# Spatial-bias setup of the gMLP mixer: layer-norm shift and spatial bias folded through a ones matmul and a per-partition column

A Trainium2 kernel in Tile, reviewed for correctness before it was run.

## The reference

~~~python
import jax, jax.numpy as jnp
from jax import lax
import numpy as np
D_MODEL = 1024
BATCH = 1
SEQ = 2048
DEPTH = 1
N_MIXERS = 4
HEAD_DIM = 64
FOX_HEADS = D_MODEL // HEAD_DIM
SB_HEADS = D_MODEL // HEAD_DIM
Q_BLOCK = 128
GM_CHUNK = 128
GM_WIDTH = D_MODEL
GM_GROUPS = 8
GM_GROUP_DIM = GM_WIDTH // GM_GROUPS
CONV_WIDTH = 31
FFN_HIDDEN = -(-8 * D_MODEL // (3 * 256)) * 256
DN_ALPHA = (2.0 * DEPTH) ** 0.25
DN_BETA = (8.0 * DEPTH) ** -0.25
N_GM = (DEPTH + 3) // N_MIXERS
N_FOX = (DEPTH + 2) // N_MIXERS
N_SB = (DEPTH + 1) // N_MIXERS
N_CV = DEPTH // N_MIXERS
LN_EPS = 1e-5
NEG_INF = -1e30
kernel_name = "hybrid_interleaved_gmlp_fox_stickbreak_conformer"
def _layer_norm(x, g, b):
    xf = x.astype(jnp.float32)
    mu = jnp.mean(xf, axis=-1, keepdims=True)
    xc = xf - mu
    var = jnp.mean(xc * xc, axis=-1, keepdims=True)
    return (xc * lax.rsqrt(var + LN_EPS) * g + b).astype(x.dtype)
def _gmlp_mixer(h, w_in, b_in, ln_g, ln_b, w_s, b_s, w_out):
    B, S, _ = h.shape
    z = jax.nn.gelu(h @ w_in + b_in, approximate=False)
    u, v = jnp.split(z, 2, axis=-1)
    v = _layer_norm(v, ln_g, ln_b)
    nc = S // GM_CHUNK
    v5 = v.reshape(B, nc, GM_CHUNK, GM_GROUPS, GM_GROUP_DIM)
    causal = jnp.tril(jnp.ones((GM_CHUNK, GM_CHUNK), dtype=w_s.dtype))
    w_m = w_s * causal
    sv = jnp.einsum('gts,bnsgc->bntgc', w_m, v5) + b_s.T[None, None, :, :, None]
    y = u * sv.reshape(B, S, GM_WIDTH)
    return y @ w_out
def _fox_mixer(h, w_in, b_f, w_out):
    B, S, D = h.shape
    H = FOX_HEADS
    scale = HEAD_DIM ** -0.5
    proj = h @ w_in
    q, k, v, f_logit = jnp.split(proj, [D, 2 * D, 3 * D], axis=-1)
    to_heads = lambda t: t.reshape(B, S, H, HEAD_DIM).transpose(0, 2, 1, 3)
    q, k, v = to_heads(q), to_heads(k), to_heads(v)
    log_f = jax.nn.log_sigmoid((f_logit + b_f).astype(jnp.float32))
    F = jnp.cumsum(log_f, axis=1).transpose(0, 2, 1)
    nb = S // Q_BLOCK
    kpos = jnp.arange(S)
    qb = q.reshape(B, H, nb, Q_BLOCK, HEAD_DIM).transpose(2, 0, 1, 3, 4)
    Fb = F.reshape(B, H, nb, Q_BLOCK).transpose(2, 0, 1, 3)
    pb = kpos.reshape(nb, Q_BLOCK)
    def block(args):
        q_blk, F_blk, q_pos = args
        s = jnp.einsum('bhqd,bhkd->bhqk', q_blk, k).astype(jnp.float32) * scale
        s = s + F_blk[..., None] - F[:, :, None, :]
        s = jnp.where(kpos[None, :] <= q_pos[:, None], s, NEG_INF)
        p = jax.nn.softmax(s, axis=-1).astype(v.dtype)
        return jnp.einsum('bhqk,bhkd->bhqd', p, v)
    o = lax.map(block, (qb, Fb, pb))
    o = o.transpose(1, 0, 3, 2, 4).reshape(B, S, D)
    return o @ w_out
def _stick_breaking_mixer(h, w_in, w_out):
    B, S, D = h.shape
    H = SB_HEADS
    scale = HEAD_DIM ** -0.5
    q, k, v = jnp.split(h @ w_in, 3, axis=-1)
    to_heads = lambda t: t.reshape(B, S, H, HEAD_DIM).transpose(0, 2, 1, 3)
    q, k, v = to_heads(q), to_heads(k), to_heads(v)
    nb = S // Q_BLOCK
    kpos = jnp.arange(S)
    qb = q.reshape(B, H, nb, Q_BLOCK, HEAD_DIM).transpose(2, 0, 1, 3, 4)
    pb = kpos.reshape(nb, Q_BLOCK)
    def block(args):
        q_blk, q_pos = args
        z = jnp.einsum('bhqd,bhkd->bhqk', q_blk, k).astype(jnp.float32) * scale
        mask = kpos[None, :] < q_pos[:, None]
        log_beta = jax.nn.log_sigmoid(z)
        log_1m = jnp.where(mask, jax.nn.log_sigmoid(-z), 0.0)
        rest = lax.cumsum(log_1m, axis=3, reverse=True) - log_1m
        a = jnp.where(mask, jnp.exp(log_beta + rest), 0.0).astype(v.dtype)
        return jnp.einsum('bhqk,bhkd->bhqd', a, v)
    o = lax.map(block, (qb, pb))
    o = o.transpose(1, 0, 3, 2, 4).reshape(B, S, D)
    return o @ w_out
def _conformer_conv_mixer(h, w_in, b_in, dw, dw_b, ln_g, ln_b, w_out, b_out):
    D = h.shape[-1]
    a, g = jnp.split(h @ w_in + b_in, 2, axis=-1)
    y = a * jax.nn.sigmoid(g)
    y = lax.conv_general_dilated(
        y, dw[:, None, :], window_strides=(1,), padding=[(CONV_WIDTH - 1, 0)],
        dimension_numbers=('NWC', 'WIO', 'NWC'), feature_group_count=D) + dw_b
    y = jax.nn.silu(_layer_norm(y, ln_g, ln_b))
    return y @ w_out + b_out
def _swiglu(h, w_in, w_out):
    g, u = jnp.split(h @ w_in, 2, axis=-1)
    return (jax.nn.silu(g) * u) @ w_out
def setup_inputs(seed: int = 0) -> dict:
    key = jax.random.key(seed)
    ks = iter(jax.random.split(key, 40))
    D = D_MODEL
    f32 = jnp.float32
    nrm = lambda shape, s: jax.random.normal(next(ks), shape, f32) * s
    gain = lambda shape: 1.0 + nrm(shape, 0.02)
    return {
        "x": nrm((BATCH, SEQ, D), 1.0),
        "c": nrm((BATCH, D), 1.0),
        "mod_w": nrm((DEPTH, D, 6 * D), 0.1 * D ** -0.5),
        "mod_b": nrm((DEPTH, 6 * D), 0.01),
        "ln1_g": gain((DEPTH, D)),
        "ln1_b": nrm((DEPTH, D), 0.02),
        "ln2_g": gain((DEPTH, D)),
        "ln2_b": nrm((DEPTH, D), 0.02),
        "ffn_w_in": nrm((DEPTH, D, 2 * FFN_HIDDEN), D ** -0.5),
        "ffn_w_out": nrm((DEPTH, FFN_HIDDEN, D), FFN_HIDDEN ** -0.5 * DN_BETA),
        "gm_w_in": nrm((N_GM, D, 2 * GM_WIDTH), D ** -0.5),
        "gm_b_in": nrm((N_GM, 2 * GM_WIDTH), 0.02),
        "gm_ln_g": gain((N_GM, GM_WIDTH)),
        "gm_ln_b": nrm((N_GM, GM_WIDTH), 0.02),
        "gm_w_s": nrm((N_GM, GM_GROUPS, GM_CHUNK, GM_CHUNK), 0.5 * GM_CHUNK ** -0.5),
        "gm_b_s": gain((N_GM, GM_GROUPS, GM_CHUNK)),
        "gm_w_out": nrm((N_GM, GM_WIDTH, D), GM_WIDTH ** -0.5 * DN_BETA),
        "fox_w_in": nrm((N_FOX, D, 3 * D + FOX_HEADS), D ** -0.5),
        "fox_b_f": jax.random.uniform(next(ks), (N_FOX, FOX_HEADS), f32, 1.0, 4.0),
        "fox_w_out": nrm((N_FOX, D, D), D ** -0.5 * DN_BETA),
        "sb_w_in": nrm((N_SB, D, 3 * D), D ** -0.5),
        "sb_w_out": nrm((N_SB, D, D), D ** -0.5 * DN_BETA),
        "cv_w_in": nrm((N_CV, D, 2 * D), D ** -0.5),
        "cv_b_in": nrm((N_CV, 2 * D), 0.02),
        "cv_dw": nrm((N_CV, CONV_WIDTH, D), CONV_WIDTH ** -0.5),
        "cv_dw_b": nrm((N_CV, D), 0.02),
        "cv_ln_g": gain((N_CV, D)),
        "cv_ln_b": nrm((N_CV, D), 0.02),
        "cv_w_out": nrm((N_CV, D, D), D ** -0.5 * DN_BETA),
        "cv_b_out": nrm((N_CV, D), 0.02),
    }
def reference(x, c, mod_w, mod_b, ln1_g, ln1_b, ln2_g, ln2_b, ffn_w_in, ffn_w_out,
              gm_w_in, gm_b_in, gm_ln_g, gm_ln_b, gm_w_s, gm_b_s, gm_w_out,
              fox_w_in, fox_b_f, fox_w_out,
              sb_w_in, sb_w_out,
              cv_w_in, cv_b_in, cv_dw, cv_dw_b, cv_ln_g, cv_ln_b, cv_w_out, cv_b_out):
    c_act = jax.nn.silu(c)
    for l in range(DEPTH):
        m, j = l % N_MIXERS, l // N_MIXERS
        mod = c_act @ mod_w[l] + mod_b[l]
        sh1, sc1, g1, sh2, sc2, g2 = [t[:, None, :] for t in jnp.split(mod, 6, axis=-1)]
        h = x * (1.0 + sc1) + sh1
        if m == 0:
            y = _gmlp_mixer(h, gm_w_in[j], gm_b_in[j], gm_ln_g[j], gm_ln_b[j],
                            gm_w_s[j], gm_b_s[j], gm_w_out[j])
        elif m == 1:
            y = _fox_mixer(h, fox_w_in[j], fox_b_f[j], fox_w_out[j])
        elif m == 2:
            y = _stick_breaking_mixer(h, sb_w_in[j], sb_w_out[j])
        else:
            y = _conformer_conv_mixer(h, cv_w_in[j], cv_b_in[j], cv_dw[j], cv_dw_b[j],
                                      cv_ln_g[j], cv_ln_b[j], cv_w_out[j], cv_b_out[j])
        x = _layer_norm(DN_ALPHA * x + (1.0 + g1) * y, ln1_g[l], ln1_b[l])
        h = x * (1.0 + sc2) + sh2
        y = _swiglu(h, ffn_w_in[l], ffn_w_out[l])
        x = _layer_norm(DN_ALPHA * x + (1.0 + g2) * y, ln2_g[l], ln2_b[l])
    return x
_first_inputs = setup_inputs
def setup_inputs(seed=0):
    import zlib
    import numpy as np
    out = dict(_first_inputs(seed))
    spreads = {}
    factors = {'mod_b': 6.272,
     'ln1_g': 2.766,
     'ln2_g': 7.476,
     'ln2_b': 7.857,
     'gm_b_in': 7.957,
     'gm_ln_g': 60.575,
     'gm_ln_b': 59.057,
     'gm_b_s': 22.36,
     'ln1_b': 6.089}
    for name, (base, spread) in spreads.items():
        noise = np.random.default_rng([zlib.crc32(name.encode()), seed]).standard_normal(out[name].shape)
        drawn = base * np.exp(spread * noise) if base else spread * noise
        out[name] = __import__('jax').numpy.asarray(drawn.astype(out[name].dtype))
    for name, factor in factors.items():
        out[name] = (out[name] * factor).astype(out[name].dtype)
    return out
_narrow_inputs = setup_inputs
def setup_inputs(seed=0):
    out = dict(_narrow_inputs(seed))
    wider = {'ln2_g': 3.07, 'ln2_b': 3.07, 'gm_ln_g': 4.04, 'gm_ln_b': 4.01, 'gm_b_s': 3.67}
    for name, times in wider.items():
        mean = out[name].mean()
        out[name] = (mean + times * (out[name] - mean)).astype(out[name].dtype)
    return out
_drawn_inputs = setup_inputs
def setup_inputs(seed=0):
    import zlib
    import numpy as np
    out = dict(_drawn_inputs(seed))
    spreads = {}
    factors = {}
    for name, (base, spread) in spreads.items():
        noise = np.random.default_rng([zlib.crc32(name.encode()), seed]).standard_normal(out[name].shape)
        drawn = base * np.exp(spread * noise) if base else spread * noise
        out[name] = __import__('jax').numpy.asarray(drawn.astype(out[name].dtype))
    for name, factor in factors.items():
        out[name] = (out[name] * factor).astype(out[name].dtype)
    return out
~~~

## The kernel before

This version passed the check below.

~~~python
from contextlib import ExitStack
import concourse.bass as bass
import concourse.tile as tile
from concourse import mybir
from concourse.masks import make_identity
from concourse._compat import with_exitstack
F32 = mybir.dt.float32
F32R = mybir.dt.float32r
AF = mybir.ActivationFunctionType
ALU = mybir.AluOpType
P = 128
D = 1024
S = 2048
TB = 512
NB = S // TB
NT = TB // P
ND = D // P
NK = ND // 2
NP = 11
ALPHA = 2.0 ** 0.25
EPS = 1e-5
A_OF = {1: "A11", 2: "A12", 3: "S4", 4: "A22", 5: "S1", 6: "S2", 7: "S3"}
B_OF = {1: "B11", 2: "B21", 3: "B22", 4: "T4", 5: "T1", 6: "T2", 7: "T3"}
A_AT = {n: i for i, n in enumerate(("A11", "A12", "A22", "S1", "S2", "S3", "S4"))}
@with_exitstack
def gmlp_swiglu_layer(
    ctx: ExitStack,
    tc: tile.TileContext,
    inp_x, xT, c, modwT, modb,
    wv, wu, wo, wf, wd,
    ws, bs, cols, bv, lnb, ln1g, ln1b, ln2g, ln2b,
    out,
):
    nc = tc.nc
    const = ctx.enter_context(tc.tile_pool(name="const", bufs=1))
    small = ctx.enter_context(tc.tile_pool(name="small", bufs=4))
    psum = ctx.enter_context(tc.tile_pool(name="psum", bufs=8, space=bass.MemoryType.PSUM))
    dram = ctx.enter_context(tc.tile_pool(name="dram", bufs=1, space=bass.MemoryType.DRAM))
    for side, pad in (("left", 416), ("right", 480)):
        pads = ctx.enter_context(tc.tile_pool(name=f"pad_{side}", bufs=1, side=side))
        nc.vector.memset(pads.tile([P, pad // 4], F32, name=f"pad_{side}"), 0.0)
    ROW, HALF, UNIT = ([P, D], F32), ([P, 512], F32), ([P, 2, 512], F32R)
    cur, n = {}, [0]
    def phase(side, **tags):
        st = ExitStack()
        for tag, (bufs, kind) in tags.items():
            n[0] += 1
            p = st.enter_context(tc.tile_pool(name=f"{tag}{n[0]}", bufs=bufs, side=side, reuse_waits="tile"))
            cur[tag] = (p, kind)
        return st
    def new(tag, name, kind=None):
        p, (shape, dt) = cur[tag][0], kind or cur[tag][1]
        return p.tile(shape, dt, tag=tag, name=name)
    lo, hi = slice(0, 512), slice(512, 1024)
    def add(o, a, b):
        nc.vector.tensor_tensor(out=o, in0=a, in1=b, op=ALU.add)
    def sub(o, a, b):
        nc.gpsimd.tensor_tensor(out=o, in0=a, in1=b, op=ALU.subtract)
    def bank(name):
        return psum.tile([P, 512], F32, tag="ps", name=name)
    def parts(src, name, tag):
        o = new(tag, name, UNIT)
        nc.scalar.copy(out=o[:, 0, :], in_=src)
        nc.vector.tensor_tensor(out=o[:, 1, :], in0=src, in1=o[:, 0, :].bitcast(F32), op=ALU.subtract)
        return o
    HL = ((0, 0), (0, 1), (1, 0))
    ident = const.tile([P, P], F32, name="ident")
    make_identity(nc, ident)
    ones = const.tile([P, P], F32, name="ones")
    nc.vector.memset(ones, 1.0)
    mhalf = const.tile([P, 1], F32, name="mhalf")
    nc.gpsimd.memset(mhalf, -0.5)
    modc = const.tile([P, 48], F32, name="modc")
    modbc = const.tile([P, 48], F32, name="modbc")
    nc.gpsimd.dma_start(out=modbc, in_=modb)
    colc = const.tile([P, 2 * ND], F32, name="colc")
    nc.gpsimd.dma_start(out=colc, in_=cols)
    def mod_col(k, d, plus, tag="lt"):
        j = k * ND + d
        w = new(tag, f"modw{j}")
        nc.sync.dma_start(out=w, in_=modwT[j])
        nc.vector.scalar_tensor_tensor(
            out=w, in0=w, scalar=1.0, in1=env["cact"], op0=ALU.mult, op1=ALU.mult,
            accum_out=modc[:, j : j + 1],
        )
        nc.vector.tensor_scalar(
            modc[:, j : j + 1], modc[:, j : j + 1], modbc[:, j : j + 1], plus, ALU.add, ALU.add
        )
        return modc[:, j : j + 1]
    def mod_of(to, k, d, plus, tag="lt"):
        def make():
            to[d] = mod_col(k, d, plus, tag)
        return make
    def bcast(vec, name, tag="late"):
        t = new(tag, name)
        nc.sync.dma_start(out=t, in_=vec.partition_broadcast(P))
        return t
    def spread(k, name, tag="late"):
        line = dram.tile([ND, P], F32, name=f"{name}_line")
        nc.sync.dma_start(out=line.rearrange("d p -> p d"), in_=modc[:, k * ND : (k + 1) * ND])
        t = new(tag, name)
        nc.sync.dma_start(out=t, in_=line.rearrange("d p -> (d p)").partition_broadcast(P))
        return t
    def bn(r, st, q):
        nc.vector.bn_stats(out=st[:, q, :], in_=r[:, q * 512 : (q + 1) * 512])
    def norm_of(st, name):
        mv = small.tile([P, 2], F32, tag="mv", name=f"{name}_mv")
        nc.vector.bn_aggr(out=mv, in_=st)
        ve = small.tile([P, 1], F32, tag="ve", name=f"{name}_ve")
        nc.vector.tensor_scalar(ve, mv[:, 1:2], EPS, None, ALU.add)
        rs = small.tile([P, 1], F32, tag="rs", name=f"{name}_rs")
        nc.gpsimd.tensor_tensor(out=rs, in0=ve, in1=mhalf, op=ALU.pow)
        nw = small.tile([P, 1], F32, tag="nw", name=f"{name}_nw")
        nc.vector.scalar_tensor_tensor(out=nw, in0=rs, scalar=ve, in1=rs, op0=ALU.mult, op1=ALU.mult)
        nc.vector.tensor_scalar(nw, nw, -0.5, 1.5, ALU.mult, ALU.add)
        nc.vector.tensor_tensor(out=rs, in0=rs, in1=nw, op=ALU.mult)
        return mv[:, 0:1], rs
    def normalise(r, st, name):
        mu, rs = norm_of(st, name)
        nm = small.tile([P, 1], F32, tag="nm", name=f"{name}_nm")
        nc.vector.scalar_tensor_tensor(out=nm, in0=mu, scalar=-1.0, in1=rs, op0=ALU.mult, op1=ALU.mult)
        nc.scalar.activation(r, r, AF.Identity, bias=nm, scale=rs)
    def norms_of(sts, name):
        m = len(sts)
        def sm(tag, shape):
            return small.tile([P, *shape], F32, tag=f"{tag}{m}", name=f"{name}_{tag}")
        mv = sm("mvs", [m, 2])
        for t in range(m):
            nc.vector.bn_aggr(out=mv[:, t, :], in_=sts[t])
        ve, rs, nw, nm = (sm(tag, [m]) for tag in ("ves", "rss", "nws", "nms"))
        nc.vector.tensor_scalar(ve, mv[:, :, 1], EPS, None, ALU.add)
        nc.gpsimd.tensor_tensor(out=rs, in0=ve, in1=mhalf.broadcast_to([P, m]), op=ALU.pow)
        nc.vector.tensor_tensor(out=nw, in0=rs, in1=rs, op=ALU.mult)
        nc.vector.tensor_tensor(out=nw, in0=nw, in1=ve, op=ALU.mult)
        nc.vector.tensor_scalar(nw, nw, -0.5, 1.5, ALU.mult, ALU.add)
        nc.vector.tensor_tensor(out=rs, in0=rs, in1=nw, op=ALU.mult)
        nc.vector.scalar_tensor_tensor(out=nm, in0=mv[:, :, 0], scalar=-1.0, in1=rs, op0=ALU.mult, op1=ALU.mult)
        return [(mv[:, t, 0:1], rs[:, t : t + 1], nm[:, t : t + 1]) for t in range(m)]
    def stats_tile(name, groups=2):
        return small.tile([P, groups, 6], F32, tag=f"st{groups}", name=f"{name}_st", bufs=20 if groups == 2 else 1)
    def ahead(makers, depth=2):
        made = [m() for m in makers[:depth]]
        def results():
            for i in range(len(makers)):
                if i + depth < len(makers):
                    made.append(makers[i + depth]())
                yield made[i]
        return results()
    x1d = [dram.tile([TB, D], F32, name=f"x1d{b}") for b in range(NB)]
    hop = [[[dram.tile([P, 2, TB], F32, name=f"hop{o}_{k}_{sb}") for sb in range(2)] for k in range(NK)] for o in range(7)]
    hraw = [[[dram.tile([P, TB], F32, name=f"hraw{q}_{k}_{sb}") for sb in range(2)] for k in range(NK)] for q in range(2)]
    aop = [[[dram.tile([P, TB], F32, name=f"aop{o}_{k}_{sb}") for sb in range(2)] for k in range(NP)] for o in range(7)]
    def start():
        cact = new("bc", "cact")
        nc.sync.dma_start(out=cact, in_=c.partition_broadcast(P))
        nc.scalar.activation(cact, cact, AF.Silu)
        env["cact"] = cact
    sh1, sc1, g1, sh2, sc2, g2 = ([None] * ND for _ in range(6))
    env = {}
    def setup_spatial():
        wm = new("bc", "wm")
        nc.sync.dma_start(out=wm, in_=ws)
        wm3 = wm.rearrange("s (g t) -> s g t", t=P)
        nc.gpsimd.affine_select(
            out=wm3, in_=wm3,
            pattern=[[0, 8], [1, P]], compare_op=ALU.is_ge, fill=0.0, base=0, channel_multiplier=-1,
        )
        lb = new("lt", "lnb_bc")
        nc.sync.dma_start(out=lb, in_=lnb.partition_broadcast(P))
        bsr = new("lt", "bs_row")
        nc.sync.dma_start(out=bsr[0:1, :], in_=bs)
        tb = new("bc", "tb")
        for q in range(2):
            ps = bank(f"tb_ps{q}")
            for i in range(4):
                g = 4 * q + i
                sl = slice(g * P, (g + 1) * P)
                nc.tensor.matmul(ps[:, i * P : (i + 1) * P], lhsT=lb[:, sl], rhs=wm[:, sl], start=True, stop=False)
                nc.tensor.matmul(ps[:, i * P : (i + 1) * P], lhsT=ones[0:1, :], rhs=bsr[0:1, sl], start=False, stop=True)
            nc.scalar.copy(out=tb[:, q * 512 : (q + 1) * 512], in_=ps)
        env["wm"], env["tb"] = wm, tb
    wot = {n: [dram.tile([P, 2, 512], F32, name=f"wo{n}_{k}") for k in range(NK)] for n in B_OF.values()}
    def wo_prep(k):
        w = []
        def load():
            for q in range(2):
                w.append(new("lt", f"wo{k}_{q}"))
                nc.sync.dma_start(out=w[q], in_=wo[(q * NK + k) * P : (q * NK + k + 1) * P, :])
        def store(n, src):
            nc.sync.dma_start(out=wot[n][k], in_=parts(src, f"wo{n}_{k}", "w").bitcast(F32))
        def scale(q):
            nc.vector.tensor_tensor(out=w[q], in0=w[q], in1=env["g1"], op=ALU.mult)
            for n, cs in ((("B11", lo),), (("B21", lo), ("B22", hi)))[q]:
                store(n, w[q][:, cs])
        def totals():
            b11, b12, b21, b22 = w[0][:, lo], w[0][:, hi], w[1][:, lo], w[1][:, hi]
            for n, o, a, b in (("T1", b11, b12, b11), ("T3", b12, b22, b12), ("T2", b22, b22, b11), ("T4", b21, b21, b22)):
                nc.vector.tensor_tensor(out=o, in0=a, in1=b, op=ALU.subtract)
                store(n, o)
        return lambda: (load(), scale(0), scale(1), totals())
    def mixer(sb, jobs, u_done):
        blocks = (2 * sb, 2 * sb + 1)
        h = ({}, {})
        def also(*step):
            for f in jobs.get(step, ()):
                f()
        def h_piece(d):
            if sc1[d] is None:
                mod_of(sh1, 0, d, 0.0, "lt")()
                mod_of(sc1, 1, d, 1.0, ("lc", "bc")[d % 2])()
            if sb:
                r = new("lt", f"xT{sb}_{d}")
                nc.sync.dma_start(out=r, in_=xT[d, :, 2 * sb * TB : 2 * (sb + 1) * TB])
                nc.scalar.activation(r, r, AF.Identity, bias=sh1[d], scale=sc1[d])
            for x, b in enumerate(blocks):
                if sb:
                    rx = r[:, x * TB : (x + 1) * TB]
                else:
                    rx = new("u", f"xT{b}_{d}", HALF)
                    nc.sync.dma_start(out=rx, in_=xT[d, :, b * TB : (b + 1) * TB])
                    nc.scalar.activation(rx, rx, AF.Identity, bias=sh1[d], scale=sc1[d])
                h[x][d] = parts(rx, f"h{b}_{d}", ("hA", "hB")[x])
        def wv_piece(y, k):
            r = new("xs", f"wv{sb}_{y}{k}_raw", HALF)
            nc.sync.dma_start(out=r, in_=wv[k * P : (k + 1) * P, y * 512 : (y + 1) * 512])
            return parts(r, f"wv{sb}_{y}{k}", "w")
        def v_operand(y, k):
            if y == 0:
                h_piece(k)
            return wv_piece(y, k)
        vrow = {}
        made = ahead([lambda y=y, k=k: v_operand(y, k) for y in range(2) for k in range(ND)])
        for y in range(2):
            ps = [[bank(f"v{blocks[x]}_{t}{y}_ps") for t in range(NT)] for x in range(2)]
            for k in range(ND):
                w = next(made)
                for x in range(2):
                    for t in range(NT):
                        for part, wpart in HL:
                            nc.tensor.matmul(
                                ps[x][t], lhsT=h[x][k][:, part, t * P : (t + 1) * P], rhs=w[:, wpart, :],
                                start=(k == 0 and part == 0 and wpart == 0), stop=(k == ND - 1 and part == 1),
                            )
                also("v", y, k)
            for x in range(2):
                for t in range(NT):
                    if y == 0:
                        vrow[x, t] = new("late", f"v{blocks[x]}_{t}")
                    cs = (lo, hi)[y]
                    add(vrow[x, t][:, cs], ps[x][t], env["bv"][:, cs])
        u = {}
        def norm_v(x):
            rows = [vrow[x, t] for t in range(NT)]
            sts = [stats_tile(f"lnv{blocks[x]}_{t}") for t in range(NT)]
            for r, st in zip(rows, sts):
                nc.scalar.activation(r, r, AF.Gelu)
                for q in range(2):
                    bn(r, st, q)
            for r, (mu, rs, nm) in zip(rows, norms_of(sts, f"lnv{blocks[x]}")):
                nc.scalar.activation(r, r, AF.Identity, bias=nm, scale=rs)
        def wu_pieces(i):
            r = new("xs", f"wu{sb}_{i}_raw")
            nc.sync.dma_start(out=r, in_=wu[i])
            return [parts(r[:, cs], f"wu{sb}_{i}{q}", "w") for q, cs in enumerate((lo, hi))]
        def u_tile(x, i, w):
            p = bank(f"u{blocks[x]}_{i}_ps")
            for d in range(ND):
                for wpart, part in HL:
                    nc.tensor.matmul(
                        p, lhsT=w[d // 4][:, wpart, (d % 4) * P : (d % 4 + 1) * P], rhs=h[x][d][:, part, :],
                        start=(d == 0 and wpart == 0 and part == 0), stop=(d == ND - 1 and wpart == 1),
                    )
            u[x, i] = new("u", f"u{blocks[x]}_{i}")
            nc.scalar.activation(u[x, i], p, AF.Gelu, bias=colc[:, i : i + 1])
        def s_tile(x, i):
            p = bank(f"s{blocks[x]}_{i}_ps")
            ts_ = slice(i * P, (i + 1) * P)
            for t in range(NT):
                nc.tensor.matmul(
                    p[:, t * P : (t + 1) * P], lhsT=vrow[x, t][:, ts_], rhs=env["wm"][:, ts_], start=True, stop=True,
                )
            sv = new("sv", f"sv{blocks[x]}_{i}")
            nc.vector.scalar_tensor_tensor(
                out=sv.rearrange("c (n t) -> c n t", t=P),
                in0=p.rearrange("c (n t) -> c n t", t=P),
                scalar=colc[:, ND + i : ND + i + 1],
                in1=env["tb"][:, ts_].unsqueeze(1).broadcast_to([P, NT, P]),
                op0=ALU.mult, op1=ALU.add,
            )
            nc.vector.tensor_tensor(out=u[x, i], in0=sv, in1=u[x, i], op=ALU.mult)
        made = ahead([lambda i=i: wu_pieces(i) for i in range(ND)], 1)
        norm_v(0)
        norm_v(1)
        spatial = {3: (0, 1), 4: (2,), 5: (3, 4), 6: (5,), 7: (6, 7)}
        for i in range(ND):
            w = next(made)
            for x in range(2):
                u_tile(x, i, w)
            also("u", i)
            for f in spatial.get(i, ()):
                for x in range(2):
                    s_tile(x, f)
        u_done()
        A = {(x, y, k): u[x, 4 * y + k] for x in range(2) for y in range(2) for k in range(NK)}
        s1 = [new("late", f"s1_{sb}_{q}") for q in range(2)]
        def left_y(pr, k):
            a11, a12, a21, a22 = (A[x, y, k] for x in range(2) for y in range(2))
            t = s1[k // 2][:, (k % 2) * 512 : (k % 2 + 1) * 512]
            p = parts({1: a11, 2: a12, 6: a11, 5: t, 7: a21, 3: a12, 4: a22}[pr], f"y{sb}_S{pr}{k}", "hB")
            sums = {
                1: ((t, a21, a22, ALU.add), (a21, a11, a21, ALU.subtract)),
                2: ((a11, t, a11, ALU.subtract), (a12, a12, a11, ALU.subtract)),
            }
            for o, a, b, op in sums.get(pr, ()):
                nc.vector.tensor_tensor(out=o, in0=a, in1=b, op=op)
            return p
        def right_y(pr, k):
            w = new("w", f"y{sb}_T{pr}{k}")
            nc.sync.dma_start(out=w.bitcast(F32), in_=wot[B_OF[pr]][k])
            return w
        rows = [[], []]
        def x_rows(x):
            for t in range(NT):
                r = new("late", f"r{blocks[x]}_{t}")
                row = blocks[x] * TB + t * P
                nc.sync.dma_start(out=r, in_=inp_x[row : row + P, :])
                rows[x].append(r)
        sts = [[stats_tile(f"ln1_{b}_{t}") for t in range(NT)] for b in blocks]
        def with_x(x, t, cs, ps):
            o = rows[x][t][:, cs]
            nc.vector.scalar_tensor_tensor(out=o, in0=o, scalar=ALPHA, in1=ps, op0=ALU.mult, op1=ALU.add)
        def evacuate(pr, j, ps):
            if pr in (1, 6, 7, 4):
                x, y = {1: (0, 0), 6: (0, 1), 7: (1, 1), 4: (1, 0)}[pr]
                with_x(x, j, (lo, hi)[y], ps[j])
            if pr in (2, 3):
                o = rows[0][j][:, (lo, hi)[pr == 3]]
                add(o, ps[j], o)
            if pr == 7:
                o = rows[1][j][:, hi]
                add(o, z[j], o)
            for p, x, y in ((2, 0, 0), (3, 0, 1), (7, 1, 1), (4, 1, 0)):
                if p == pr:
                    bn(rows[x][j], sts[x][j], y)
        norms = {}
        def norm(x, t):
            if t == 0:
                norms[x] = norms_of(sts[x], f"ln1_{blocks[x]}")
            for mu, rs, nm in norms[x][t : t + 1]:
                r = rows[x][t]
                nc.vector.scalar_tensor_tensor(out=r, in0=r, scalar=mu, in1=env["ln1g"], op0=ALU.subtract, op1=ALU.mult)
                nc.vector.scalar_tensor_tensor(out=r, in0=r, scalar=rs, in1=env["ln1b"], op0=ALU.mult, op1=ALU.add)
                nc.sync.dma_start(out=x1d[blocks[x]][t * P : (t + 1) * P, :], in_=r)
        order = (1, 2, 6, 5, 7, 3, 4)
        made = ahead([lambda pr=pr, k=k: (left_y(pr, k), right_y(pr, k)) for pr in order for k in range(NK)], 3)
        z = None
        x_rows(0)
        for pr in order:
            also("y", pr)
            if pr == 5:
                x_rows(1)
            if pr in (1, 2, 5):
                ps = [bank(f"y{sb}_{pr}_{j}") for j in range(4)]
                if pr == 1:
                    chain = ps
                if pr == 5:
                    z = ps
            ps = chain if pr in (1, 6, 7, 4) else z if pr == 3 else ps
            for k in range(NK):
                a, w = next(made)
                for j in range(4):
                    for part, wpart in HL:
                        nc.tensor.matmul(
                            ps[j], lhsT=a[:, part, j * P : (j + 1) * P], rhs=w[:, wpart, :],
                            start=(k == 0 and part == 0 and wpart == 0 and pr in (1, 2, 5)), stop=(k == NK - 1 and part == 1),
                            skip_group_check=True,
                        )
            for j in range(4):
                evacuate(pr, j, ps)
            if pr == 3 and sb:
                for t in range(NT):
                    norm(0, t)
        return [[lambda x=x, t=t: norm(x, t) for t in range(NT)] for x in range(2)]
    def h2_part(b, i, cols_of, tag, ptags):
        sb = b // 2
        def store(n, src):
            ptags.append(ptags.pop(0))
            o = parts(src, f"h2{n}_{sb}_{i}p", ptags[-1])
            nc.sync.dma_start(out=hop[A_AT[n]][i][sb], in_=o.bitcast(F32))
        pair = new(tag, f"h2_{b}_{i}", ROW)
        h = [pair[:, lo], pair[:, hi]]
        for q, r in enumerate(h):
            d = i + q * NK
            p = bank(f"h2T{b}_{d}_ps")
            for t in range(NT):
                nc.tensor.transpose(p[:, t * P : (t + 1) * P], cols_of(t, q), ident)
            nc.scalar.activation(r, p, AF.Identity, bias=sh2[d], scale=sc2[d])
        if b % 2 == 0:
            for q, n in enumerate(("A11", "A12")):
                nc.sync.dma_start(out=hraw[q][i][sb], in_=h[q])
                store(n, h[q])
        else:
            pair = new(tag, f"h2a1_{b}_{i}", ROW)
            for q in range(2):
                nc.sync.dma_start(out=pair[:, q * 512 : (q + 1) * 512], in_=hraw[q][i][sb])
            a11, a12, a21, a22 = pair[:, lo], pair[:, hi], *h
            store("A22", a22)
            nc.gpsimd.tensor_tensor(out=a22, in0=a21, in1=a22, op=ALU.add)
            sub(a21, a11, a21)
            sub(a11, a22, a11)
            sub(a12, a12, a11)
            for n, src in (("S1", a22), ("S2", a11), ("S3", a21), ("S4", a12)):
                store(n, src)
    def a_operands(r0, r1, name):
        a11, a21, a12, a22 = r0[0], r0[1], r1[0], r1[1]
        s = [new("s", f"{name}_s{i}") for i in range(4)]
        nc.gpsimd.tensor_tensor(out=s[0], in0=a21, in1=a22, op=ALU.add)
        nc.gpsimd.tensor_tensor(out=s[2], in0=a11, in1=a21, op=ALU.subtract)
        nc.gpsimd.tensor_tensor(out=s[1], in0=s[0], in1=a11, op=ALU.subtract)
        nc.gpsimd.tensor_tensor(out=s[3], in0=a12, in1=s[1], op=ALU.subtract)
        return {"A11": a11, "A12": a12, "A22": a22, "S1": s[0], "S2": s[1], "S3": s[2], "S4": s[3]}
    def load_ops(sb, names):
        def tag_of(n, k):
            return "late" if n in ("A22", "S3") or (n == "S4" and k > 1) else "ops" + n
        out = {}
        for n in names:
            out[n] = []
            for k in range(NK):
                t = new(tag_of(n, k), f"h2{n}_{sb}_{k}", UNIT)
                nc.sync.dma_start(out=t.bitcast(F32), in_=hop[A_AT[n]][k][sb])
                out[n].append(t)
        return out
    def ffn_in(sb, ops, between={}):
        def product(ps, w, a, first):
            for k in range(NK):
                for wpart, part in HL:
                    nc.tensor.matmul(
                        ps, lhsT=w[:, wpart, k * P : (k + 1) * P], rhs=a[k][:, part, :],
                        start=(first and k == 0 and wpart == 0 and part == 0),
                        stop=(k == NK - 1 and wpart == 1),
                        skip_group_check=True,
                    )
        B = {}
        def weight(fp, pr, gu):
            nm = f"f{sb}_{fp}{'gu'[gu]}"
            if pr == 1:
                b1, b2 = new("raw2", f"{nm}_b1"), new("raw2", f"{nm}_b2")
                nc.sync.dma_start(out=b1, in_=wf[fp, gu, :, :D])
                nc.sync.dma_start(out=b2, in_=wf[fp, gu, :, D:])
                B[gu] = b1[:, lo], b1[:, hi], b2[:, lo], b2[:, hi]
            b11, b12, b21, b22 = B[gu]
            if pr == 5:
                sub(b11, b12, b11)
            elif pr == 6:
                sub(b11, b22, b11)
            elif pr == 7:
                sub(b12, b22, b12)
            elif pr == 4:
                sub(b21, b21, b11)
            return parts({2: b21, 3: b22, 4: b21, 7: b12}.get(pr, b11), f"{nm}_w{pr}", "w")
        order = (1, 2, 5, 6, 7, 4, 3)
        weights = ahead([
            lambda fp=fp, pr=pr, gu=gu: weight(fp, pr, gu) for fp in range(NP) for pr in order for gu in range(2)
        ], 4)
        for fp in range(NP):
            X, Y, Z, c1, u1, u2 = {}, {}, {}, {}, {}, {}
            for pr in order:
                for gu in range(2):
                    nm = f"f{sb}_{fp}{'gu'[gu]}"
                    w = next(weights)
                    a = ops[A_OF[pr]]
                    if pr == 1:
                        X[gu] = bank(f"{nm}_X")
                        product(X[gu], w, a, True)
                        c1[gu] = new("c", f"{nm}_c1")
                        nc.scalar.copy(out=c1[gu], in_=X[gu])
                    elif pr == 2:
                        Y[gu] = bank(f"{nm}_Y")
                        product(Y[gu], w, a, True)
                        nc.vector.tensor_tensor(out=c1[gu], in0=Y[gu], in1=c1[gu], op=ALU.add)
                    elif pr == 6:
                        product(X[gu], w, a, False)
                        u1[gu] = new("c", f"{nm}_u1")
                        nc.scalar.copy(out=u1[gu], in_=X[gu])
                    elif pr == 5:
                        Z[gu] = bank(f"{nm}_Z")
                        product(Z[gu], w, a, True)
                    elif pr == 7:
                        product(X[gu], w, a, False)
                        u2[gu] = new("c", f"{nm}_u2")
                        nc.scalar.copy(out=u2[gu], in_=X[gu])
                        nc.vector.tensor_tensor(out=u2[gu], in0=Z[gu], in1=u2[gu], op=ALU.add)
                    elif pr == 4:
                        product(X[gu], w, a, False)
                    elif pr == 3:
                        product(Z[gu], w, a, False)
                        nc.vector.tensor_tensor(out=u1[gu], in0=Z[gu], in1=u1[gu], op=ALU.add)
                if (fp, pr) in between:
                    between[fp, pr]()
            for cc in (c1, u2, u1):
                nc.scalar.activation(cc[0], cc[0], AF.Silu)
                nc.vector.tensor_tensor(out=cc[0], in0=cc[0], in1=cc[1], op=ALU.mult)
            a21 = new("c", f"a21_{sb}_{fp}")
            nc.scalar.activation(a21, X[0], AF.Silu)
            nc.vector.tensor_tensor(out=a21, in0=X[1], in1=a21, op=ALU.mult)
            for n, src in a_operands((c1[0], a21), (u1[0], u2[0]), f"aop{sb}_{fp}").items():
                nc.sync.dma_start(out=aop[A_AT[n]][fp][sb], in_=src)
    wdt = {n: [dram.tile([P, 512], F32, name=f"wd{n}_{k}") for k in range(NP)] for n in B_OF.values()}
    def wd_prep(k):
        w = []
        def store(n, src):
            nc.sync.dma_start(out=wdt[n][k], in_=src)
        def load():
            for q in range(2):
                for cs in (lo, hi):
                    w.append(new("c", f"wd{k}_{q}{cs.start}"))
                    nc.sync.dma_start(out=w[-1], in_=wd[(2 * k + q) * P : (2 * k + q + 1) * P, cs])
        def scale(q):
            for i, cs in enumerate((lo, hi)):
                b = w[2 * q + i]
                nc.vector.tensor_tensor(out=b, in0=b, in1=env["g2"][:, cs], op=ALU.mult)
                if (q, i) != (0, 1):
                    store(("B11", None, "B21", "B22")[2 * q + i], b)
        def total(n):
            b11, b12, b21, b22 = w
            o, a, b = {"T1": (b11, b12, b11), "T3": (b12, b22, b12), "T2": (b22, b22, b11), "T4": (b21, b21, b22)}[n]
            nc.vector.tensor_tensor(out=o, in0=a, in1=b, op=ALU.subtract)
            store(n, o)
        return [load, lambda: scale(0), lambda: scale(1)] + [lambda n=n: total(n) for n in ("T1", "T3", "T2", "T4")]
    def finish(b, t, r, st, e):
        row = b * TB + t * P
        if e is None:
            mu, rs = norm_of(st, f"ln2_{b}_{t}")
            for cs in (lo, hi):
                nc.vector.scalar_tensor_tensor(
                    out=r[:, cs], in0=r[:, cs], scalar=mu, in1=env["ln2g"][:, cs], op0=ALU.subtract, op1=ALU.mult
                )
                nc.vector.scalar_tensor_tensor(
                    out=r[:, cs], in0=r[:, cs], scalar=rs, in1=env["ln2b"][:, cs], op0=ALU.mult, op1=ALU.add
                )
                nc.sync.dma_start(out=out[row : row + P, cs], in_=r[:, cs])
        else:
            normalise(r, st, f"ln2_{b}_{t}")
            nc.gpsimd.tensor_tensor(out=r, in0=r, in1=env["ln2g"], op=ALU.mult)
            e.tensor_tensor(out=r, in0=r, in1=env["ln2b"], op=ALU.add)
            nc.sync.dma_start(out=out[row : row + P, :], in_=r)
    prs = [(sb, p) for sb in range(2) for p in range(NT)]
    def right(pr, k, tag="w"):
        t = new("ld", f"wdl{pr}_{k}")
        nc.sync.dma_start(out=t, in_=wdt[B_OF[pr]][k])
        return parts(t, f"wd{pr}_{k}_w", tag)
    def left(pr, k, sb, tag="w", ld="ld"):
        t = new(ld, f"al{pr}_{k}{sb}")
        nc.sync.dma_start(out=t, in_=aop[A_AT[A_OF[pr]]][k][sb])
        return parts(t, f"alw{pr}_{k}{sb}", tag)
    def mm(ps, a, w, p, k, first, cs=slice(0, 512)):
        for part, wpart in HL:
            nc.tensor.matmul(
                ps[:, cs], lhsT=a[:, part, p * P : (p + 1) * P], rhs=w[:, wpart, cs],
                start=(first and part == 0 and wpart == 0), stop=(k == NP - 1 and part == 1),
                skip_group_check=True,
            )
    def ffn_out():
        both = phase(
            "left", acc1=(8, ROW), acc0=(8, ROW), w2=(5, UNIT), ld2=(3, HALF), xr=(6, HALF), late=(2, ROW), fin=(NP, UNIT),
        )
        r1 = [new("acc1", f"o1_{sb}{p}") for sb, p in prs]
        r0 = [new("acc0", f"o0_{sb}{p}") for sb, p in prs]
        st0 = [stats_tile(f"ln2_{2 * sb}_{p}") for sb, p in prs]
        st1 = [stats_tile(f"ln2_{2 * sb + 1}_{p}") for sb, p in prs]
        def operands(pr, k):
            return wl[k] if pr == 4 else right(pr, k), [left(pr, k, sb, ("w", "w2")[sb], ("ld", "ld2")[sb]) for sb in range(1 if pr == 4 else 2)]
        x1 = {}
        quarter = {2: (0, lo), 5: (1, hi), 3: (0, hi), 4: (1, lo)}
        def x1_load(pr, i):
            half, cs = quarter[pr]
            sb, p = prs[i]
            t = x1[pr, i] = new("xr", f"xr{pr}_{i}")
            nc.sync.dma_start(out=t, in_=x1d[2 * sb + half][p * P : (p + 1) * P, cs])
        def with_x1(pr, i, ps, o, cs=slice(0, 512)):
            if (pr, i) not in x1:
                x1_load(pr, i)
            nc.vector.scalar_tensor_tensor(
                out=o, in0=x1[pr, i][:, cs], scalar=ALPHA, in1=ps[:, cs], op0=ALU.mult, op1=ALU.add
            )
        def evacuate(pr, i, ps):
            if pr in quarter:
                half, cs = quarter[pr]
                with_x1(pr, i, ps, (r0, r1)[half][i][:, cs])
            else:
                o = {1: r0[i][:, lo], 6: r0[i][:, hi], 7: r1[i][:, hi]}[pr]
                add(o, ps, o)
        def affine(b, t, r, norm, e):
            row = b * TB + t * P
            mu, rs, nm = norm
            if e is nc.vector:
                e.scalar_tensor_tensor(out=r, in0=r, scalar=mu, in1=env["ln2g"], op0=ALU.subtract, op1=ALU.mult)
                e.scalar_tensor_tensor(out=r, in0=r, scalar=rs, in1=env["ln2b"], op0=ALU.mult, op1=ALU.add)
            else:
                nc.scalar.activation(r, r, AF.Identity, bias=nm, scale=rs)
                e.tensor_tensor(out=r, in0=r, in1=env["ln2g"], op=ALU.mult)
                e.tensor_tensor(out=r, in0=r, in1=env["ln2b"], op=ALU.add)
            nc.sync.dma_start(out=out[row : row + P, :], in_=r)
        n0 = []
        def meanwhile(pr, k):
            if pr in quarter and NP - 6 <= k:
                i = k - (NP - 6)
                if i < 4 or pr != 4:
                    x1_load(pr, i)
            if pr == 6:
                wl.append(right(4, k, "fin"))
                if k < 8:
                    bn(r0[k], st0[k], 0)
            if pr == 7 and k < 8:
                bn(r0[k], st0[k], 1)
                if k % 4 == 3:
                    n0.extend(norms_of(st0[k - 3 : k + 1], f"ln2_{k // 4 * 2}"))
            i = k - 4 if pr == 7 else NP - 4 + k if pr == 4 else -1
            if 0 <= i < 8:
                sb, p = prs[i]
                affine(2 * sb, p, r0[i], n0[i], nc.vector)
            if pr == 4 and k < 8:
                bn(r1[k], st1[k], 1)
        steps = [(pr, k) for pr in (2, 5, 3, 1, 6, 7, 4) for k in range(NP)]
        wl = []
        for (pr, k), (w, a) in zip(steps, ahead([lambda pr=pr, k=k: operands(pr, k) for pr, k in steps], 3)):
            on = prs[:NT] if pr == 4 else prs
            if k == 0 and pr in (2, 5, 1):
                ps = [bank(f"o{pr}_{i}") for i in range(8)]
            for i, (sb, p) in enumerate(on):
                mm(ps[i], a[sb], w, p, k, first=(k == 0 and pr in (2, 5, 1)))
            if pr == 5 and k == 0:
                env["ln2g"] = bcast(ln2g, "ln2g_bc")
                env["ln2b"] = bcast(ln2b, "ln2b_bc")
            meanwhile(pr, k)
            if k == NP - 1:
                if pr == 4:
                    al = [left(4, k, 1, *(("w2", "ld2") if k < 5 else ("w", "ld"))) for k in range(NP)]
                for i in range(len(on)):
                    evacuate(pr, i, ps[i])
        for p in range(NT):
            bn(r1[p], st1[p], 0)
        n1 = norms_of(st1[:NT], "ln2_1")
        for p in range(NT):
            affine(1, p, r1[p], n1[p], (nc.vector, nc.gpsimd)[p % 2])
            i = NT + p
            x1_load(4, i)
            for k in range(NP):
                mm(ps[i], al[k], wl[k], p, k, first=False)
            with_x1(4, i, ps[i], r1[i][:, lo])
            bn(r1[i], st1[i], 0)
            finish(3, p, r1[i], st1[i], nc.gpsimd if p == 0 else None)
        both.close()
    late = phase("left", lc=(2, ROW), late=(10, ROW))
    mix = phase("left", hB=(8, UNIT), u=(16, HALF), w=(6, UNIT), xs=(3, ROW), lt=(3, ROW))
    early = phase("right", hA=(8, UNIT), sv=(2, HALF), bc=(4, ROW))
    start()
    ops = {}
    def mods(to, k, plus):
        return [mod_of(to, k, d, plus) for d in range(ND)]
    def tail_load(b, i, tag):
        x1 = new(tag, f"x1c{b}_{i}", ([P, NT, 2, P], F32))
        src = x1d[b].rearrange("(t p) (q k d) -> p t q k d", p=P, q=2, d=P)
        for t in range(NT):
            nc.sync.dma_start(out=x1[:, t], in_=src[:, t, :, i, :])
        return x1
    def tail(b, i, tag, ptags, x1=None):
        x1 = x1 or tail_load(b, i, tag)
        h2_part(b, i, lambda t, q: x1[:, t, q, :], tag, ptags)
    def rows_of_ln1():
        env["ln1g"] = bcast(ln1g, "ln1g_bc", "lc")
        env["ln1b"] = bcast(ln1b, "ln1b_bc", "lc")
    jobs = {("v", 1, d): [f] for d, f in enumerate(mods(g1, 2, 1.0))}
    jobs["v", 0, 4] = [lambda: env.update(bv=bcast(bv, "bv_bc", "bc"))]
    jobs["u", 0] = [setup_spatial, lambda: env.update(g1=spread(2, "g1_bc"))]
    for k in range(NK):
        jobs["u", k + 1] = [wo_prep(k)]
    jobs["u", 6] = [rows_of_ln1]
    norm = mixer(0, jobs, lambda: None)
    jobs = {("v", 0, d): [f] for d, f in enumerate(norm[0] + norm[1])}
    for d, f in enumerate(zip(mods(sh2, 3, 0.0), mods(sc2, 4, 1.0), mods(g2, 5, 1.0))):
        jobs["v", 1, d] = f
    x1s = {}
    def x1_ahead(i):
        x1s[i] = tail_load(i // 4, i % 4, "late")
    jobs["v", 1, 6] += (lambda: x1_ahead(0),)
    for i in range(2 * NK):
        step = jobs.setdefault(("u", i if i < 3 else i - 1), [])
        step.append(lambda i=i: tail(i // 4, i % 4, "lt", ["xs", "lt"], x1s[i]))
        if i < 2 * NK - 1:
            step.append(lambda i=i: x1_ahead(i + 1))
    def following():
        early.close()
        env["ops"] = phase("right", opsA11=(4, UNIT), opsA12=(4, UNIT), raw2=(4, ROW), hr=(1, UNIT))
    jobs["y", 5] = [lambda: ops.update(load_ops(0, ("A11",)))]
    jobs["y", 7] = [lambda: ops.update(load_ops(0, ("A12",)))]
    norm = mixer(1, jobs, following)
    first = env["ops"]
    mix.close()
    rest = phase(
        "left", s=(4, HALF), opsS4=(2, UNIT), opsS2=(4, UNIT), h3=(4, ROW), c=(11, HALF), w=(6, UNIT), opsS1=(4, UNIT), g2=(1, ROW),
    )
    ops.update(load_ops(0, ("S1", "S2")))
    between = {}
    for i in range(NK):
        between[i + 1, 1] = lambda i=i: tail(2, i, "h3", ["h3", "hr"])
        between[i + 2, 6] = lambda i=i: tail(3, i, "h3", ["h3", "hr"])
    between[0, 1] = lambda: (norm[1][0](), ops.update(load_ops(0, ("S3", "A22"))))
    between[0, 2] = norm[1][1]
    between[0, 5] = norm[1][2]
    between[0, 6] = lambda: (norm[1][3](), ops.update(load_ops(0, ("S4",))))
    between[6, 3] = lambda: env.update(g2=spread(5, "g2_bc", "g2"))
    later = {}
    for k, (sb, fp) in enumerate([(0, fp) for fp in range(7, 10)] + [(1, fp) for fp in range(2, 10)]):
        for pr, step in zip((1, 2, 5, 6, 7, 4, 3), wd_prep(k)):
            (later if sb else between)[fp, pr] = step
    ffn_in(0, ops, between)
    ops = load_ops(1, ("A11", "A12", "S1", "S2", "S3", "A22", "S4"))
    ffn_in(1, ops, later)
    first.close()
    rest.close()
    late.close()
    most = phase("right", ld=(9, HALF), w=(10, UNIT))
    ffn_out()
    most.close()
def kernel(**inputs):
    import numpy as np
    import concourse.bacc as bacc
    from concourse.bass_utils import run_bass_kernel_spmd
    f = {k: np.asarray(v) for k, v in inputs.items()}
    x = f["x"][0]
    w_in = f["gm_w_in"][0]
    cols = lambda v: v.reshape(ND, P).T
    wf = f["ffn_w_in"][0].reshape(2, NK, P, 2, NP, 2, P).transpose(4, 3, 2, 0, 5, 1, 6)
    arrays = {
        "x": x,
        "xT": x.T.reshape(ND, P, S),
        "c": f["c"][0],
        "modwT": f["mod_w"][0].T.reshape(48, P, D),
        "modb": f["mod_b"][0].reshape(48, P).T,
        "wv": w_in[:, D:],
        "wu": w_in[:, :D].reshape(ND, P, ND, P).transpose(2, 1, 0, 3).reshape(ND, P, D),
        "wo": f["gm_w_out"][0],
        "wf": wf.reshape(NP, 2, P, 2 * D),
        "wd": f["ffn_w_out"][0],
        "ws": f["gm_w_s"][0].transpose(2, 0, 1).reshape(P, D),
        "bs": f["gm_b_s"][0].reshape(1, D),
        "cols": np.concatenate([cols(f["gm_b_in"][0, :D]), cols(f["gm_ln_g"][0])], axis=1),
        "bv": f["gm_b_in"][0, D:],
        "lnb": f["gm_ln_b"][0],
        "ln1g": f["ln1_g"][0],
        "ln1b": f["ln1_b"][0],
        "ln2g": f["ln2_g"][0],
        "ln2b": f["ln2_b"][0],
    }
    arrays = {f"in_{k}": np.ascontiguousarray(v) for k, v in arrays.items()}
    nc = bacc.Bacc("TRN2", target_bir_lowering=False, num_devices=1, dynamic_dma_scratch_size=4096)
    args = [
        nc.dram_tensor(k, v.shape, mybir.dt.from_np(v.dtype), kind="ExternalInput").ap()
        for k, v in arrays.items()
    ]
    args.append(nc.dram_tensor("out_x", (S, D), F32, kind="ExternalOutput").ap())
    with tile.TileContext(nc, schedule_with_timeline_sim=True) as tc:
        gmlp_swiglu_layer(tc, *args)
    r = run_bass_kernel_spmd(nc, [arrays], core_ids=[0])
    return r.results[0]["out_x"].reshape(1, S, D)
~~~

## The change

The additive term of the spatial gate is `ln_b[c] * sum_s w[s, t] + b_s[t]` for each group. This version computes the causal column sums with one 512-wide matmul against the all-ones matrix per half. One vector instruction per group then scales them by a `ln_b` column held in `colc` and adds a broadcast `bs`. The replicated `lnb` row, the one-partition `bs` row and sixteen small matmuls go away, and the left pad gives up the 32 bytes by which `colc` grows.

~~~diff
--- before.py
+++ after.py
@@ -27,17 +27,17 @@
     ctx: ExitStack,
     tc: tile.TileContext,
     inp_x, xT, c, modwT, modb,
     wv, wu, wo, wf, wd,
-    ws, bs, cols, bv, lnb, ln1g, ln1b, ln2g, ln2b,
+    ws, bs, cols, bv, ln1g, ln1b, ln2g, ln2b,
     out,
 ):
     nc = tc.nc
     const = ctx.enter_context(tc.tile_pool(name="const", bufs=1))
     small = ctx.enter_context(tc.tile_pool(name="small", bufs=4))
     psum = ctx.enter_context(tc.tile_pool(name="psum", bufs=8, space=bass.MemoryType.PSUM))
     dram = ctx.enter_context(tc.tile_pool(name="dram", bufs=1, space=bass.MemoryType.DRAM))
-    for side, pad in (("left", 416), ("right", 480)):
+    for side, pad in (("left", 384), ("right", 480)):
         pads = ctx.enter_context(tc.tile_pool(name=f"pad_{side}", bufs=1, side=side))
         nc.vector.memset(pads.tile([P, pad // 4], F32, name=f"pad_{side}"), 0.0)
     ROW, HALF, UNIT = ([P, D], F32), ([P, 512], F32), ([P, 2, 512], F32R)
     cur, n = {}, [0]
@@ -72,9 +72,9 @@
     nc.gpsimd.memset(mhalf, -0.5)
     modc = const.tile([P, 48], F32, name="modc")
     modbc = const.tile([P, 48], F32, name="modbc")
     nc.gpsimd.dma_start(out=modbc, in_=modb)
-    colc = const.tile([P, 2 * ND], F32, name="colc")
+    colc = const.tile([P, 3 * ND], F32, name="colc")
     nc.gpsimd.dma_start(out=colc, in_=cols)
     def mod_col(k, d, plus, tag="lt"):
         j = k * ND + d
         w = new(tag, f"modw{j}")
@@ -164,21 +164,20 @@
         nc.gpsimd.affine_select(
             out=wm3, in_=wm3,
             pattern=[[0, 8], [1, P]], compare_op=ALU.is_ge, fill=0.0, base=0, channel_multiplier=-1,
         )
-        lb = new("lt", "lnb_bc")
-        nc.sync.dma_start(out=lb, in_=lnb.partition_broadcast(P))
-        bsr = new("lt", "bs_row")
-        nc.sync.dma_start(out=bsr[0:1, :], in_=bs)
         tb = new("bc", "tb")
+        nc.sync.dma_start(out=tb, in_=bs.partition_broadcast(P))
         for q in range(2):
             ps = bank(f"tb_ps{q}")
+            nc.tensor.matmul(ps, lhsT=ones, rhs=wm[:, q * 512 : (q + 1) * 512], start=True, stop=True)
             for i in range(4):
                 g = 4 * q + i
                 sl = slice(g * P, (g + 1) * P)
-                nc.tensor.matmul(ps[:, i * P : (i + 1) * P], lhsT=lb[:, sl], rhs=wm[:, sl], start=True, stop=False)
-                nc.tensor.matmul(ps[:, i * P : (i + 1) * P], lhsT=ones[0:1, :], rhs=bsr[0:1, sl], start=False, stop=True)
-            nc.scalar.copy(out=tb[:, q * 512 : (q + 1) * 512], in_=ps)
+                nc.vector.scalar_tensor_tensor(
+                    out=tb[:, sl], in0=ps[:, i * P : (i + 1) * P], scalar=colc[:, 2 * ND + g : 2 * ND + g + 1],
+                    in1=tb[:, sl], op0=ALU.mult, op1=ALU.add,
+                )
         env["wm"], env["tb"] = wm, tb
     wot = {n: [dram.tile([P, 2, 512], F32, name=f"wo{n}_{k}") for k in range(NK)] for n in B_OF.values()}
     def wo_prep(k):
         w = []
@@ -743,12 +742,11 @@
         "wo": f["gm_w_out"][0],
         "wf": wf.reshape(NP, 2, P, 2 * D),
         "wd": f["ffn_w_out"][0],
         "ws": f["gm_w_s"][0].transpose(2, 0, 1).reshape(P, D),
-        "bs": f["gm_b_s"][0].reshape(1, D),
-        "cols": np.concatenate([cols(f["gm_b_in"][0, :D]), cols(f["gm_ln_g"][0])], axis=1),
+        "bs": f["gm_b_s"][0].reshape(D),
+        "cols": np.concatenate([cols(f["gm_b_in"][0, :D]), cols(f["gm_ln_g"][0]), cols(f["gm_ln_b"][0])], axis=1),
         "bv": f["gm_b_in"][0, D:],
-        "lnb": f["gm_ln_b"][0],
         "ln1g": f["ln1_g"][0],
         "ln1b": f["ln1_b"][0],
         "ln2g": f["ln2_g"][0],
         "ln2b": f["ln2_b"][0],
~~~

## The check

The check is the build for the chip, then a run in the instruction-level simulator with its race detector on. The run must end, and the outputs must be finite and agree with the reference within bounds. The ways it can end:

A. it passes
B. a data race: two accesses to the same memory (SBUF, PSUM or DRAM) that nothing orders, a PSUM bank conflict among them
C. a semaphore race: a wait that different increments can meet, or an increment or clear that is not ordered with a wait and can change what the wait sees
D. deadlock or hang: instructions wait on each other for ever, whether the build finds the cycle, the simulator stops, or the run times out
E. NaN or inf turns up in an output or on the way
F. wrong values: finite, but they differ from the reference by more than the check allows
G. a read of memory that was never written or still holds another tile's data, or an access out of bounds
H. the build refuses the kernel: no space, an operand or instruction that the hardware rules do not allow, or a check of the builder such as low-precision accumulation
I. the chip stops the program with an error

## The review, before the run

The place that deserves the least trust is the new life of `tb`. A DMA now writes it first, and the vector engine then updates it in place, in a tag with no spare slot.

**Slots of `bc` (4).** The tiles in code order are `cact`, the odd `sc1` weights d=1, 3, 5, then `bv`, then d=7, `wm` and `tb`. `bv` comes before d=7 because `ahead` runs two deep, so `h_piece(6)` is done when the job `("v", 0, 4)` fires.
- Four tiles stay live: `cact`, `bv`, `wm`, `tb`. The odd weights die after their `accum_out` instruction, so `tb` needs only a slot already released.
- In mixer 1 `sc1[d]` is set and no further `bc` tile is asked for. The order `wm`, then `tb` is as before.

**Order on `tb`.** The DMA `out=tb, in_=bs.partition_broadcast(P)` covers all 1024 columns. Each of the eight `scalar_tensor_tensor` instructions reads and writes the same `tb[:, sl]`, element for element. Tile tracks the write, the updates and the later reads in `s_tile`. `setup_spatial` runs at `("u", 0)` and the first `s_tile` at i=3, so `env["tb"]` exists.

**PSUM.** `tb_ps0` and `tb_ps1` are whole banks, as before. One matmul with `start=True, stop=True` writes all 512 fp32 columns, exactly one bank, so every column read afterwards has been written. The four vector reads wait on that matmul. No other accumulation group shares the bank. The Trainium skill's TensorE page allows a moving operand of 128×512 for all dtypes, so fp32 at 512 columns is legal. The bank's release waits on vector work that needs, besides that matmul, only the `tb` DMA and `colc`, so there is no cycle.

**Slots of `lt` (3).** Two requests vanish (`lnb_bc`, `bs_row`) and none is added. `wo_prep` still holds two at a time. Its wait on `env["g1"]` goes back to `g1` weights that come earlier in the same tag.

**Algebra.** The old product was `sum_s lnb[gP+c] * wm[s,g,t]`. The new one is `ps[c,(g,t)] = sum_s wm[s,g,t]`, the same on every partition c, times `colc[:, 2 * ND + g]`.
- `cols(v)` is `v.reshape(ND, P).T`, so column g at partition c is `ln_b[gP+c]`. It is the third block of the concatenation, at offset 16, as indexed.
- `bs` as `reshape(D)` puts (g,t) at gP+t, which matches `sl`.
- `affine_select` masks `wm` before the matmul, so only the causal part is summed. `ones` is filled over all 128 partitions.

**Operands.** Each vector instruction has one PSUM input, one SBUF input and an fp32 [P,1] scalar, all starting at partition 0. `s_tile` already uses the same form. fp32 PSUM to fp32 SBUF raises no dtype rule.

**Arguments.** `lnb` leaves both the signature and `arrays`. The order `ws, bs, cols, bv, ln1g, ln1b, ln2g, ln2b` agrees in both. No other line uses `lnb`. `bs` is now one-dimensional, which `partition_broadcast` takes as it does for `bv`.

**Space.** `colc` goes from 64 to 96 bytes per partition, and the left pad from 416 to 384. Both sizes are multiples of 32, so the sum is unchanged if `const` sits on the left. If it sat on the right, the two sides together would still total the same. The tightest phase is about 214 KiB of large pools plus under 5 KiB of small ones, the same as in the version that built.

**Numerics.** Summing first and multiplying once by `ln_b` in fp32 rounds no worse than 128 rounded products. The large `ln_b` and `b_s` scales enter as before, and nothing can overflow.

**Semaphores.** There are no hand-written increments or waits. Tile generates them all.

What remains is that the schedule moves, with one DMA destination fewer and eight vector instructions in place of two scalar copies. No dependency is left untracked.

Chances: A 94%, B 1%, C 0.5%, D 1.5%, E 0.3%, F 1%, G 0.5%, H 1%, I 0.2%.

Forecast: A

## The result

The version passed the check. It also gave the right result on a Trainium2 chip.

## Why

The change replaces how `tb` is computed and leaves its readers alone. Several places could have broken.

**The tile that is now both addend and result.** `nc.sync.dma_start(out=tb, in_=bs.partition_broadcast(P))` writes all 128 partitions and 1024 columns. Each of the eight vector instructions takes `in1=tb[:, sl]` and writes `out=tb[:, sl]`, the same elements. Tile sees the DMA's write, the update and the later read in `s_tile` as accesses to one tile and orders them. The eight slices are disjoint, so no update reads what another wrote. Had the old form `bsr[0:1, :]` been kept with `tb` as its target, partitions 1 to 127 would have been read while their bytes still belonged to an earlier `bc` tile, a read that the simulator refuses (not run).

**The slot.** `bc` has four slots. In code order its tiles are `cact`, the odd `sc1` weights 1, 3 and 5, `bv`, weight 7, `wm` and `tb`. Only `cact`, `bv`, `wm` and `tb` stay live. The first write of `tb` now waits on no matmul, so the tile may take its slot earlier than before. That harms nothing, because no `bc` tile comes after it and `wm` is still first written before it. A separate `bc` tile for the broadcast `bs` row would have made five live at once, with `cact` still needed by the mods of mixer 1 and `bv` by its `v` products (not run). In `lt` two requests disappear and none appears.

**The bank.** One matmul, `lhsT=ones, rhs=wm[:, q * 512 : (q + 1) * 512], start=True, stop=True`, writes 512 fp32 columns, which is one 2 KiB bank. The four vector reads of `ps[:, i * P : (i + 1) * P]` lie inside it and depend on that matmul. With one group per bank, no `start` can clear another group's written bits. The old code opened four groups in turn in each bank.

**The numbers.** The old matmul summed `lnb * wm` over s, but `lnb` at a fixed channel does not depend on s. It can therefore leave the sum and become a factor per channel, and the channel is the output partition. `cols(f["gm_ln_b"][0])` puts `ln_b[g*128 + c]` at partition c, column g of the third block. `scalar=colc[:, 2 * ND + g : 2 * ND + g + 1]` reads exactly that block. With `ND + g` the gain would have been used instead of the shift, which gives finite wrong values (not run). The mask is applied to `wm` before the matmul, so the sums are causal.

The host side agrees. `lnb` leaves both the signature and `arrays`, which matters because `args` is built in the order of `arrays` and bound by position. Removing it from one side only would have shifted or miscounted every later argument. `cols` is now 24 wide, as is `colc`.

The build also had to find room. `colc` takes 96 bytes per partition instead of 64, and the left pad drops from 416 to 384, so the total is unchanged. Whether the kernel would still have built with the pad left at 416 is not settled. Nor do the results say whether the change made the kernel faster, or how far the outputs moved within the bounds.

## On a chip

The Trainium skill's page on VectorE reports that a read on the same engine right after a write can be stale without a semaphore. Here the eight updates touch disjoint slices, but `s_tile` now reads `tb` on the same engine that writes it, where before ScalarE wrote it, so that order rests on what Tile emits. The reported correct result on a Trainium2 chip covers the version as built. Nothing shown says how many chip runs that was.

## The review in hindsight

The forecast was right. The step that decided it was the pairing of the algebra with the layout: "`cols(v)` is `v.reshape(ND, P).T`, so column g at partition c is `ln_b[gP+c]`", together with the offset 16 of the third block. That closed one place where a silent wrong value could enter.

The slot count for `bc`, worked out through the depth of `ahead`, closed the question of a deadlock over that tag. The byte count for `colc` against the pad closed the space question as far as code can.

One small gap remains. The review said "The order `wm`, then `tb` is as before" without adding that the first write of `tb` is now a DMA free of the matmuls, so the slot can be taken earlier. The conclusion stands because no later `bc` tile exists.

## What to carry to other kernels

When a factor is pulled out of a matmul's sum, check that it does not depend on the contracted index, and check on which axis of the output it then lies. When a tile's first writer changes, count the live tiles of its tag again and confirm that the new writer covers every partition that is read. When host arrays are bound by position, check that the signature and the array list lose the same name.
